# A change to a kernel

A Trainium2 kernel in Tile. Each change is traced through the code before it is run; then its result is given, and at the end why.

## The inputs

From the reference program:

~~~python
D_MODEL = 1024
BATCH = 1
SEQ = 256
DEPTH = 1
CHUNK = 64
D_MIX = D_MODEL
C_CONV = D_MIX // 4
CONV_WIDTH = 31
N_HEADS = 8
HEAD_DIM = 64
D_ATT = N_HEADS * HEAD_DIM
D_Q_LAT = 256
D_KV_LAT = 128
IDX_HEADS = 8
IDX_DIM = 64
TOPK_MAX = 256
Q_BLOCK = 128
C_POOL = D_MIX // 4
POOL_WINDOWS = (2, 4, 8, 16)
POOL_GROUP = C_POOL // 4
N_GROUPS = 4
EXPERTS_PER_GROUP = 8
N_EXPERTS = N_GROUPS * EXPERTS_PER_GROUP
D_EXPERT = 512
MOE_BLOCK = 128
EPS = 1e-6
IN_SPLITS = (C_CONV, C_CONV, D_Q_LAT, D_KV_LAT, IDX_HEADS * IDX_DIM, IDX_DIM, IDX_HEADS, C_POOL)
N_IN = sum(IN_SPLITS)
D_MIX_2 = D_MODEL
GDN_HEADS = 4
GDN_HEAD_DIM = 128
GDN_WIDTH = GDN_HEADS * GDN_HEAD_DIM
SC_WIDTH = D_MIX_2 - GDN_WIDTH
SC_GROUPS = 8
GDN_CONV = 4
SC_CONV = 3
D_FF = -(-8 * D_MODEL // (3 * 256)) * 256
RMS_EPS = 1e-6
L2_EPS = 1e-6
Q_OFF = 0
K_OFF = GDN_WIDTH
V_OFF = 2 * GDN_WIDTH
Z_OFF = 3 * GDN_WIDTH
A_OFF = 4 * GDN_WIDTH
BETA_OFF = A_OFF + GDN_HEADS
SCB_OFF = BETA_OFF + GDN_HEADS
def setup_inputs(seed=0):
    out = dict(first_inputs(seed))
    for name, value in second_inputs(seed + 1).items():
        if name != "x":
            out[name + "_2"] = value
    return out
def setup_inputs(seed=0):
    import zlib
    import numpy as np
    out = dict(_drawn_inputs(seed))
    spreads = {}
    factors = {'norm1_g': 3.602,
     'conv_b': 8.0,
     'conv_ln_g': 7.347,
     'conv_ln_b': 28.91,
     'q_norm_g': 8.0,
     'kv_norm_g': 5.277,
     'pool_scale': 3.126,
     'router_g_b': 64.0,
     'router_e_b': 38.137,
     'norm1_w_2': 5.738,
     'A_log_2': 2.834,
     'gdn_norm_w_2': 194.545,
     'norm2_w_2': 46.238,
     'norm_f_w_2': 7.767,
     'norm2_g': 4.396,
     'dt_bias_2': 3.642}
    for name, (base, spread) in spreads.items():
        noise = np.random.default_rng([zlib.crc32(name.encode()), seed]).standard_normal(out[name].shape)
        drawn = base * np.exp(spread * noise) if base else spread * noise
        out[name] = __import__('jax').numpy.asarray(drawn.astype(out[name].dtype))
    for name, factor in factors.items():
        out[name] = (out[name] * factor).astype(out[name].dtype)
    return out
~~~

## The kernel

This version passes the check below. Parts that the changes do not touch are left out, as marked.

~~~python
from contextlib import ExitStack
import numpy as np
import concourse.bass as bass
import concourse.tile as tile
from concourse import mybir
F32 = mybir.dt.float32
F32R = mybir.dt.float32r
BF = mybir.dt.bfloat16
I32 = mybir.dt.int32
U32 = mybir.dt.uint32
AF = mybir.ActivationFunctionType
OP = mybir.AluOpType
AX = mybir.AxisListType
PSUM = bass.MemoryType.PSUM
D = 1024
EPS = 1e-6
NEG = -1.0e38
GONE = -3.0e38
# ... lines 19 to 25 left out
PCOLS = [("c", 8), ("c2", 8), ("n1g", 8), ("n2g", 8), ("n1w2", 8), ("n2w2", 8), ("fg", 8), ("nf", 8),
         ("mb0", 16), ("mb1", 16), ("mb2", 16), ("ab0", 16), ("ab1", 16), ("ab2", 16), ("pk", 24),
         ("convk", 62), ("convb", 2), ("lng", 2), ("lnb", 2), ("qng", 2), ("kvg", 1),
         ("pscale", 2), ("router", 8 * 36), ("ab", 64), ("cqkv", 48), ("csh", 12)]
BCOLS = [("rbias", 36), ("alog", 4), ("dtb", 4), ("gnw", 128)]
KCOLS = [("ident", 128), ("tri", 128), ("io64", 64), ("io32", 32)]
GCOLS = [("btri", 128), ("bone", 128), ("half", 256), ("ist", 64), ("mk", 64), ("mkT", 64),
         ("m1", 64), ("m1T", 64), ("mT", 5 * 64)]
POFF, NP = _offsets(PCOLS)
BOFF, NB = _offsets(BCOLS)
KOFF, NK = _offsets(KCOLS)
GOFF, NG = _offsets(GCOLS)
def build(tc, A, dbg=None):
    nc = tc.nc
    ctx = ExitStack()
    dbg = dbg or {}
    def tap(name, ap):
        if name in dbg:
            nc.sync.dma_start(dbg[name], ap)
    con = ctx.enter_context(tc.tile_pool(name="con", bufs=1))
    ring = ctx.enter_context(tc.tile_pool(name="ring", bufs=4))
    res = ctx.enter_context(tc.tile_pool(name="res", bufs=1))
    early = ExitStack()
    ring2 = early.enter_context(tc.tile_pool(name="ring2", bufs=3))
    loads, tiles, index = [], {}, {}
    def want(name, shape, parts):
        index[name] = len(loads)
        loads.append((name, shape, parts))
    mw = A["mod_w"].rearrange("(p k) n -> p k n", k=8)
    aw = A["w_ada_2"].rearrange("(p k) n -> p k n", k=8)
    wi = A["w_in"].rearrange("(k p) n -> p k n", p=128)
    wo = A["w_out"].rearrange("(c p) n -> p c n", p=128)
    def mod_loads(name, w, c0):
# ... lines 59 to 76 stand in the diff
        w3e = A["exp_w3"][e].rearrange("(p k) f -> p k f", k=8)
        for k in range(0, 8, 4):
            want(f"w13_{e}_{k}", [128, 2, 4, 512],
                 [((slice(None), 0), w1e[:, k:k + 4]), ((slice(None), 1), w3e[:, k:k + 4])])
        want(f"w2_{e}", [128, 2, 2048],
             [(None, A["exp_w2"][e].rearrange("(h p c) n -> p h (c n)", h=2, c=2))])
    w2i = A["w_in_2"].rearrange("(k p) n -> p k n", p=128)
    BASE2 = dict(k=512, q=0, v=1024, z=1536, c=2568, h=3080, b=2056)
    def in2(n):
        want("w2i_" + n, [128, 8, 512], [(None, w2i[:, :, BASE2[n]:BASE2[n] + 512])])
    def ad(g, k):
        c0 = 2048 * g
        want(f"ada{g}_{k}", [128, 2, 2048], [(None, aw[:, k:k + 2, c0:c0 + 2048])])
    in2("k")
    in2("q")
    in2("v")
    ad(1, 0)
    in2("z")
    ad(1, 2)
    in2("c")
    ad(1, 4)
    in2("h")
    ad(1, 6)
    in2("b")
    for k in range(0, 8, 2):
        ad(2, k)
    wo2 = A["w_out_2"].rearrange("(c p) n -> p c n", p=128)
    for c in (4, 0):
        want(f"wo2_{c}", [128, 4, 1024], [(None, wo2[:, c:c + 4])])
# ... lines 106 to 108 left out
    for f in range(0, 2816, 512):
        n = min(512, 2816 - f)
        want(f"wg_{f}", [128, 8, n], [(None, wga[:, :, f:f + n])])
        want(f"wu_{f}", [128, 8, n], [(None, wup[:, :, f:f + n])])
        want(f"wd_{f}", [128, n // 128, 1024], [(None, wdn[:, f // 128:(f + n) // 128])])
    RING = 7
    nload = [0]
    def pump(upto):
        while nload[0] < min(upto, len(loads)):
# ... lines 118 to 121 left out
            t = rp.tile([128, 4096], F32, name="ring")
# ... lines 123 to 127 left out
            for sub, src in parts:
                dst = v if sub is None else v[sub]
                if len(src.shape) == 3 and len(dst.shape) == 2:
                    dst = dst.rearrange("p (a b) -> p a b", a=src.shape[1])
                nc.sync.dma_start(dst, src)
            tiles[name] = v
            nload[0] += 1
    def get(name):
        pump(index[name] + 1)
        return tiles[name]
# ... lines 138 to 140 left out
    ones = con.tile([128, 32], F32, name="ones")
    nc.gpsimd.memset(ones, 1.0)
    mhalf = con.tile([128, 8], F32, name="mhalf")
    nc.gpsimd.memset(mhalf, -0.5)
    def P(name, i=None, n=1):
        o, w = POFF[name]
        return par[:, o:o + w] if i is None else par[:, o + i:o + i + n]
# ... lines 148 to 153 left out
    ident = K("ident")
    x1T = res.tile([128, 8, 256], F32, name="x1T")
    fs = ExitStack()
    fr = fs.enter_context(tc.tile_pool(name="fr", bufs=1))
    fps = fs.enter_context(tc.tile_pool(name="fps", bufs=1, space=PSUM))
    def bank():
        return fps.tile([128, 512], F32, name="bank", bufs=6)
    def side():
        return fps.tile([128, 512], F32, name="side", bufs=1)
    def f4(name):
        return fr.tile([128, 1024], F32, name=name, tag="f4", bufs=6)
    X = [f4("X") for _ in range(2)]
# ... lines 166 to 170 left out
    nc.scalar.dma_start(brow, A["brow"].to_broadcast([128, NB]))
# ... lines 172 to 174 left out
    nc.vector.tensor_copy(cr, cs[:, :, :, None].to_broadcast([128, 2, 8, 32]))
    def mod_rows(name, which):
        ps = fps.tile([128, 512], F32, name="mod")
        for k in range(8):
            w = get(f"{name}_{k // 2 * 2}")
            for j in range(4):
                nc.tensor.matmul(ps[32 * j:32 * j + 32, :], cr[:, which, k, :], w[:, k % 2, 512 * j:512 * j + 512],
                                 start=(k == 0), stop=(k == 7))
        R = fr.tile([128, 512], F32, name="modR")
        nc.vector.tensor_copy(R, ps)
        return R
    def rsqrt(r, ss, scale):
        nc.vector.tensor_scalar(r, ss, scale, EPS, op0=OP.mult, op1=OP.add)
        nc.gpsimd.tensor_tensor(r, r, mhalf[:, :r.shape[1]], op=OP.pow)
    def row_cols(pool, bk, R):
        pt = bk()
        for b in range(4):
            nc.tensor.transpose(pt[:, 128 * b:128 * b + 128], R[:, 128 * b:128 * b + 128], ident)
        return pt
    def half_cols(pt, h):
        return pt.rearrange("p (b h j x) -> p h j b x", b=4, h=2, j=2)[:, h, :, :, 0]
    def c8(ap):
        return ap.rearrange("p (j b) -> p j b", j=2)
    def acc_start(halves_, name, which):
        for k in range(8):
            w = get(f"{name}_{k // 2 * 2}")
            sc = cs[:, which, k:k + 1]
            for s in range(2):
                r = slice(1024 * s, 1024 * s + 1024)
                acc = halves_[s]
                if k == 0:
                    nc.vector.tensor_scalar(acc, w[:, 0, r], sc, None, op0=OP.mult)
                else:
                    nc.vector.scalar_tensor_tensor(acc, w[:, k % 2, r], sc, acc, op0=OP.mult, op1=OP.add)
        return halves_
    def acc_cols(pool, bk, acc, pk=None):
        ps = bk()
        for j in range(4):
            if pk is None:
                src = acc[j // 2][:, 512 * (j % 2):512 * (j % 2) + 512]
            else:
                src = acc[pk].rearrange("q (p k) -> q k p", k=8)
                src = src[:, 4 * (j % 2):4 * (j % 2) + 4, :]
            nc.tensor.matmul(ps[32 * j:32 * j + 32, :], ones, src, start=True, stop=True)
        R = pool.tile([128, 512], F32, name="modR")
        nc.scalar.activation(R, ps, AF.Copy)
        return row_cols(pool, bk, R)
    def col_sums(pool, bk, items, nq):
        ps = bk()
        left, seen = {}, set()
        for q, _, _ in items:
            left[q] = left.get(q, 0) + 1
# ... lines 227 to 233 left out
        pt = ps[:, 256:512]
        for a in range(2):
            nc.tensor.transpose(pt[:, n * a:n * a + n], sr[:n, 128 * a:128 * a + 128], ident[:n, :n])
        return pt[:, :2 * n].rearrange("p (a q x) -> p a q x", a=2, q=nq)[:, :, :, 0]
    def tok_row(dst, col):
        for a in range(2):
            nc.tensor.transpose(dst[:, 128 * a:128 * a + 128], col[:, a:a + 1].to_broadcast([128, 128]), ident)
    def tools(pool):
        def split(src, a, b):
            v = []
            for n in ("wH", "wL"):
                w = pool.tile([128, 528], F32R, name=n, bufs=3)[:, :a * b]
                v.append(w.rearrange("p (a b) -> p a b", a=a) if a > 1 else w)
            d = [x.rearrange("p a (r c) -> p a r c", c=src.shape[-1]) if len(src.shape) == 4 else x for x in v]
            nc.scalar.activation(d[0], src, AF.Copy)
            nc.vector.tensor_sub(d[1], src, d[0])
            return v
        def prodT(ps, w, c0, h):
            if c0 is not None:
                w = w[:, :, c0:c0 + 128]
            for q in range(0, 8, 4):
                wH, wL = split(w[:, q:q + 4], 4, 128)
                for k in range(4):
                    nc.tensor.matmul(ps, wH[:, k], h[0][:, q + k], start=(q + k == 0), stop=False)
                    nc.tensor.matmul(ps, wL[:, k], h[0][:, q + k], start=False, stop=False)
                for k in range(4):
                    nc.tensor.matmul(ps, wH[:, k], h[1][:, q + k], start=False, stop=(q + k == 7))
        def down(pss, w, h, first, last):
            for k in range(8):
                if k % 4 == 0:
                    wH, wL = split(w[:, 128 * k:128 * k + 512], 1, 512)
                c = slice(128 * (k % 4), 128 * (k % 4) + 128)
                for i, (lw, rh) in enumerate(((wH, h[0]), (wH, h[1]), (wL, h[0]))):
                    nc.tensor.matmul(pss[k // 2][:, 256 * (k % 2):256 * (k % 2) + 256], lw[:, c], rh,
                                     start=first and i == 0 and k % 2 == 0, stop=last and i == 2,
                                     skip_group_check=True)
        return split, prodT, down
    ss1 = fr.tile([128, 2], F32, name="ss1")
    r1 = fr.tile([128, 2], F32, name="r1")
    xh = [f4("xh") for _ in range(2)]
    for a in range(2):
        nc.scalar.activation(xh[a], X[a], AF.Square, accum_out=ss1[:, a:a + 1])
    rsqrt(r1, ss1, 1.0 / D)
    for a in range(2):
        nc.vector.tensor_scalar(xh[a], X[a], r1[:, a:a + 1], None, op0=OP.mult)
    def transposed(src, kk, ps):
        for j in range(2):
            for a in range(2):
                c = 128 * (2 * kk + j)
                nc.tensor.transpose(ps[:, 256 * j + 128 * a:256 * j + 128 * a + 128], src[a][:, c:c + 128], ident)
        return ps
    R0 = mod_rows("mod0", 0)
    for kk in range(4):
        nc.scalar.activation(x1T[:, 2 * kk:2 * kk + 2], transposed(X, kk, bank()), AF.Copy)
    hps = [transposed(xh, kk, bank()) for kk in range(4)]
    pt = row_cols(fr, bank, R0)
    G1 = fr.tile([128, 8], F32, name="G1")
    S1 = fr.tile([128, 8], F32, name="S1")
    nc.vector.tensor_add(c8(G1), half_cols(pt, 1), c8(P("mb0", 8, 8)))
# ... lines 293 to 307 stand in the diff
    for c in range(0, 4, 2):
        ps = bank()
        for j in range(2):
            zT(ps[:, 256 * j:256 * j + 256], wq, 128 * (c + j))
        nc.scalar.activation(qiT[:, c:c + 2], ps, AF.Copy)
    ps = bank()
    zT(ps[:, :256], wk[:, :, None, 0:64].to_broadcast([128, 8, 2, 64]), None)
    nc.scalar.activation(kiT, ps[:, :256], AF.Copy)
    uw = fr.tile([128, 2, 264], F32, name="uw")
    pss = [bank(), bank()]
    for q in range(0, 8, 2):
        wH, wL = split(wk[:, q:q + 2, 64:328], 2, 264)
        for a in (1, 0):
            r = slice(128 * a, 128 * a + 128)
            for k in range(2):
                for i, (hh, rw) in enumerate(((0, wH), (0, wL), (1, wH))):
                    nc.tensor.matmul(pss[a][:, :264], hT[hh][:, q + k, r], rw[:, k],
                                     start=(q + k + i == 0), stop=(q + k + i == 9))
# ... lines 326 to 331 stand in the diff
    for a in (1, 0):
        S = 128 + 128 * a
        rel = {}
        for hp in range(0, 8, 4):
            pss = [bank(), bank()]
            for i in range(2):
                for s in range(2):
                    c = hp // 2 + i
                    nc.tensor.matmul(pss[s][:, 256 * i:256 * i + S],
                                     qiT[64 * s:64 * s + 64, c, 128 * a:128 * a + 128],
                                     kiT[64 * s:64 * s + 64, :S], start=True, stop=True)
            for s in range(2):
                rt = fr.tile([128, 2, 256], F32, name="rel", tag="r2", bufs=3)
                nc.scalar.activation(rt[:, :, :S], pss[s].rearrange("p (a b) -> p a b", a=2)[:, :, :S],
                                     AF.Relu)
                for i in range(2):
                    rel[hp + 2 * i + s] = rt[:, i, :S]
        for n, h in enumerate([0, 2, 1, 3, 4, 6, 5, 7]):
            if n == 0:
                nc.vector.tensor_scalar(acc[:, a, :S], rel[h], uw[:, a, h:h + 1], 0.0, op0=OP.mult, op1=OP.add)
            elif n < 7:
                nc.vector.scalar_tensor_tensor(acc[:, a, :S], rel[h], uw[:, a, h:h + 1], acc[:, a, :S],
                                               op0=OP.mult, op1=OP.add)
            else:
                for q in range(2):
                    V = 128 * a + 64 * q + 64
                    r = slice(64 * q, 64 * q + 64)
                    nc.vector.scalar_tensor_tensor(work[r, a, :V], rel[h][r, :V], uw[r, a, h:h + 1],
                                                   acc[r, a, :V], op0=OP.mult, op1=OP.add)
    tap("score", work)
    wa = get("win_a")
    U = fr.tile([128, 2, 286], F32, name="U")
    nc.gpsimd.memset(U[:, :, 0:30], 0.0)
    sg = fr.tile([128, 2, 256], F32, name="sg", tag="r2", bufs=3)
    psg = bank()
    for j in range(2):
        zT(psg[:, 256 * j:256 * j + 256], wa, 256 + 128 * j)
    nc.scalar.activation(sg, psg, AF.Sigmoid)
    psv = bank()
    for j in range(2):
        zT(psv[:, 256 * j:256 * j + 256], wa, 128 * j)
    nc.vector.tensor_mul(U[:, :, 30:], psv.rearrange("p (a b) -> p a b", a=2), sg)
    V = fr.tile([128, 2, 256], F32, name="V")
    kc = [[P("convk", 31 * j + t) for t in range(31)] for j in range(2)]
    for t in range(31):
        if t == 0:
            nc.scalar.activation(V[:, 1], U[:, 1, 0:256], AF.Identity, bias=P("convb", 1), scale=kc[1][t])
        else:
# ... lines 380 to 438 stand in the diff
        for i in range(2):
            for s in range(2):
                r = slice(64 * s, 64 * s + 64)
                nc.tensor.matmul(pss[s][:, 256 * i:256 * i + 256], wuk[r, c + i, :], qT[r, c + i, :],
                                 start=True, stop=True)
# ... lines 444 to 463 stand in the diff
        for a in (1, 0):
            S = 128 + 128 * a
            Lg[a] = f4("Lg").rearrange("p (h t) -> p h t", h=4)
            for h in range(0, 4, 2):
                ps = bank()
                for j in range(2):
                    nc.tensor.matmul(ps[:, 256 * j:256 * j + S], qaT[hh][:, h + j, 128 * a:128 * a + 128],
                                     kvT[:, :S], start=True, stop=True)
                l2 = Lg[a][:, h:h + 2, :S]
                nc.vector.tensor_add(l2, ps.rearrange("p (a b) -> p a b", a=2)[:, :, :S],
                                     sbias[:, a, None, :S].to_broadcast([128, 2, S]))
                nc.vector.tensor_reduce(mx[:, a, h:h + 2], l2, AX.X, OP.max)
                nc.vector.tensor_scalar(nmx[:, a, h:h + 2], mx[:, a, h:h + 2], -0.125, None, op0=OP.mult)
                for j in range(h, h + 2):
                    nc.scalar.activation(Lg[a][:, j, :S], Lg[a][:, j, :S], AF.Exp, bias=nmx[:, a, j:j + 1],
                                         scale=0.125, accum_out=sm[:, a, j:j + 1])
                nc.vector.reciprocal(sm[:, a, h:h + 2], sm[:, a, h:h + 2])
                for j in range(h, h + 2):
                    nc.vector.tensor_scalar(Lg[a][:, j, :S], Lg[a][:, j, :S], sm[:, a, j:j + 1], None, op0=OP.mult)
        ctxT = f4("ctxT").rearrange("p (h t) -> p h t", h=4)
        for a in (1, 0):
            pc = bank()
            for b in range(a + 1):
                pp = bank()
                for j in range(4):
                    nc.tensor.transpose(pp[:, 128 * j:128 * j + 128], Lg[a][:, j, 128 * b:128 * b + 128], ident)
                pT = fr.tile([128, 512], F32, name="pT", tag="r2", bufs=3)
                if b:
                    nc.vector.tensor_copy(pT, pp)
                else:
                    nc.scalar.activation(pT, pp, AF.Copy)
                nc.tensor.matmul(pc, kvt[:, b], pT, start=(b == 0), stop=(b == a))
            nc.scalar.activation(ctxT[:, :, 128 * a:128 * a + 128], pc.rearrange("p (a b) -> p a b", a=4), AF.Copy)
        ps = bank()
        for j in range(2):
            for s in range(2):
                h = 2 * j + s
                nc.tensor.matmul(ps[64 * s:64 * s + 64, 256 * j:256 * j + 256],
# ... lines 502 to 525 stand in the diff
        else:
            nc.vector.scalar_tensor_tensor(V[:, 0], U[:, 0, t:t + 256], kc[0][t], V[:, 0], op0=OP.mult, op1=OP.add)
    psm = side()
    for j in range(2):
        for q in range(4):
            nc.tensor.matmul(psm[32 * q:32 * q + 32, :256], ones, V[:, j], start=(j == 0), stop=(j == 1))
    mean = fr.tile([128, 256], F32, name="mean", tag="q1", bufs=4)
    nc.scalar.activation(mean, psm[:, :256], AF.Copy, scale=1.0 / 256.0)
    for j in range(2):
        nc.vector.tensor_sub(V[:, j], V[:, j], mean)
    rbv = chan_rsqrt([sq1(V[:, j]) for j in range(2)], 1.0 / 256.0)
    for j in range(2):
        nc.vector.tensor_mul(V[:, j], V[:, j], rbv)
# ... lines 539 to 562 stand in the diff
    nc.vector.scalar_tensor_tensor(G2, G2, 1.0, P("n2g"), op0=OP.add, op1=OP.mult)
    nc.vector.tensor_add(c8(g2), half_cols(pt, 1), c8(P("mb2", 8, 8)))
    nc.vector.tensor_add(G2p, perm_cols(R, 0), P("pk", 8, 8))
    nc.vector.scalar_tensor_tensor(G2p, G2p, 1.0, P("pk", 16, 8), op0=OP.add, op1=OP.mult)
    rw = P("router").rearrange("p (k n) -> p k n", k=8)
    rwG = fr.tile([128, 8, 36], F32, name="rwG", tag="k2")
    nc.vector.tensor_mul(rwG, rw, G2[:, :, None].to_broadcast([128, 8, 36]))
    psb = side()
    for k in range(8):
        nc.tensor.matmul(psb[:, 0:36], S2[:, k:k + 1].to_broadcast([128, 128]), rw[:, k],
                         start=(k == 0), stop=(k == 7))
    rb2 = fr.tile([128, 36], F32, name="rb2")
    nc.vector.tensor_add(rb2, psb[:, 0:36], B("rbias"))
    w0, w1 = get("wout0"), get("wout1")
    po = [bank() for _ in range(4)]
    for n, c in enumerate((6, 7, 0, 1, 2, 3, 4, 5)):
        down(po, (w0 if c < 4 else w1)[:, c % 4], (mixT[0][:, c], mixT[1][:, c]), n == 0, n == 7)
    psl = bank()
    pst = bank()
    for k in range(8):
        nc.vector.scalar_tensor_tensor(x1T[:, k], po[k // 2][:, 256 * (k % 2):256 * (k % 2) + 256], g1[:, k:k + 1],
                                       x1T[:, k], op0=OP.mult, op1=OP.add)
    tap("x1T", x1T)
    tok_sums(pst, [sq1(x1T[:, k]) for k in range(8)])
    r2 = res.tile([128, 2], F32, name="r2")
    rsqrt(r2, pst[:, 0:2], 1.0 / D)
    for k in range(8):
        nc.tensor.matmul(psl[:36, :256], rwG[:, k], x1T[:, k], start=(k == 0), stop=(k == 7))
    lgT = fr.tile([128, 256], F32, name="lgT", tag="q1", bufs=4)[:36]
    nc.vector.tensor_copy(lgT, psl[:36, :256])
    L = res.tile([128, 2, 36], F32, name="L")
    for a in range(2):
        nc.tensor.transpose(psl[:, 256 + 36 * a:292 + 36 * a], lgT[:, 128 * a:128 * a + 128], ident[:36, :36])
        nc.vector.scalar_tensor_tensor(L[:, a], psl[:, 256 + 36 * a:292 + 36 * a], r2[:, a:a + 1], rb2,
                                       op0=OP.mult, op1=OP.add)
    R = mod_rows("ada0", 1)
    pt = row_cols(fr, side, R)
    nc.vector.tensor_add(c8(S3), half_cols(pt, 0), c8(P("ab0", 0, 8)))
    nc.vector.tensor_add(c8(G3), half_cols(pt, 1), c8(P("ab0", 8, 8)))
    nc.vector.scalar_tensor_tensor(G3, G3, 1.0, P("n1w2"), op0=OP.add, op1=OP.mult)
    tap("G3", G3)
    tap("S3", S3)
    tap("G2p", G2p)
    tap("S2p", S2p)
# ... lines 607 to 609 left out
    mps = ms.enter_context(tc.tile_pool(name="mps", bufs=1, space=PSUM))
# ... lines 611 to 613 left out
    for a in range(2):
        for b in range(2):
            ps = mps.tile([128, 512], F32, name="rt", tag=("tr", "gx", "hh", "yy")[2 * a + b])
            for j in range(4):
                nc.tensor.transpose(ps[:, 128 * j:128 * j + 128], x1T[:, 4 * b + j, 128 * a:128 * a + 128], ident)
            dst = xr[:, a, :, 64 * b:64 * b + 64]
            src = ps.rearrange("t (q k) -> t k q", k=8)
            if b:
                nc.vector.tensor_scalar(dst, src, r2[:, a:a + 1], None, op0=OP.mult)
            else:
                nc.scalar.activation(dst, src, AF.Copy, scale=r2[:, a:a + 1])
        nc.scalar.activation(xH[:, a], xr[:, a], AF.Copy)
        nc.gpsimd.tensor_sub(xL[:, a], xr[:, a], xH[:, a])
    gp = mo.tile([128, 2, 8], F32, name="gp")
    nc.gpsimd.memset(gp, -1.0e30)
# ... lines 629 to 638 left out
    nc.vector.tensor_tensor(goh, io32[:, None, 0:4].to_broadcast([128, 2, 4]),
                            gidx[:, :, None].to_broadcast([128, 2, 4]), op=OP.is_equal)
    nc.vector.tensor_scalar(goh, goh, -1.0, 1.0e30, op0=OP.add, op1=OP.mult)
    em = mo.tile([128, 2, 4, 8], F32, name="em")
    nc.vector.tensor_add(em, L[:, :, 4:36].rearrange("p a (g e) -> p a g e", g=4),
                         goh[:, :, :, None].to_broadcast([128, 2, 4, 8]))
# ... lines 645 to 652 left out
    nc.vector.tensor_tensor(oh, io32[:, None, None, :].to_broadcast([128, 2, 2, 32]),
                            eidx[:, :, :, None].to_broadcast([128, 2, 2, 32]), op=OP.is_equal)
# ... lines 655 to 658 left out
    prk = mps.tile([128, 3, 32], F32, name="prk", tag="hh")
# ... lines 660 to 675 left out
    nc.vector.tensor_sub(ex[:, :, 0:4], L[:, :, 0:4], gm[:, :, 0:1].to_broadcast([128, 2, 4]))
# ... lines 677 to 683 left out
    nc.vector.tensor_mul(oh, oh, gt[:, :, 0:2, None].to_broadcast([128, 2, 2, 32]))
    ga = mo.tile([128, 2, 32], F32, name="ga")
    nc.vector.tensor_add(ga, oh[:, :, 0], oh[:, :, 1])
    tap("rk", rk)
    tap("ga", ga)
    io64 = K("io64")
    def overflow(e, b):
# ... lines 691 to 699 left out
        ps = mps.tile([128, 8, 64], F32, name="gxo", tag="gx")
# ... lines 701 to 704 left out
        for k in range(8):
            nc.vector.tensor_scalar(xo[:, k], ps[:, k], G2p[:, k:k + 1], S2p[:, k:k + 1], op0=OP.mult, op1=OP.add)
        py = [mps.tile([128, 512], F32, name=f"yo{s}", tag=("yy", "acc0")[s]) for s in range(2)]
        for q in range(4):
            wt = mo.tile([128, 3, 1024], F32, name="wo")
            for i, n in enumerate(("exp_w1", "exp_w3")):
# ... lines 711 to 713 left out
            ph = mps.tile([128, 2, 64], F32, name="ho", tag="hh")
# ... lines 715 to 724 left out
        for a in range(2):
            nc.tensor.transpose(pm[:64, 128 * a:128 * a + 128], qg[:, a], ident)
        nc.vector.tensor_copy(mt[:64], pm[:64])
        for s in range(2):
            ys = mo.tile([128, 512], F32, name="yso", tag="YS", bufs=2)
            nc.vector.tensor_copy(ys[:64], py[s][:64])
            for j in range(4):
# ... lines 732 to 734 left out
                nc.vector.scalar_tensor_tensor(x1T[:, k], pd, g2[:, k:k + 1], x1T[:, k], op0=OP.mult, op1=OP.add)
# ... lines 736 to 741 left out
    def slots(b):
        Q = mo.tile([128, 2, 4, 64], F32R, name="Q", bufs=2)
        for a in range(2):
            nc.vector.tensor_tensor(Q[:, a], io64[:, None, :].to_broadcast([128, 4, 64]),
                                    rk[:, a, 4 * b:4 * b + 4, None].to_broadcast([128, 4, 64]),
# ... lines 747 to 749 left out
    def gather(b, k0, n):
        Q = Qs[b].rearrange("p a e i -> p a (e i)")
        ps = mps.tile([128, 2, 256], F32, name="gx", tag="gx")
        for k in range(k0, k0 + n):
            m = 0
            for src in (xH, xL):
                for a in range(2):
                    nc.tensor.matmul(ps[:, k - k0], src[:, a, k, :], Q[:, a], start=(m == 0), stop=(m == 3))
# ... lines 758 to 765 left out
    acc = [mps.tile([128, 2, 256], F32, name=f"acc{b}", tag=f"acc{b}") for b in range(4)]
    def hidden(e):
        ps = mps.tile([128, 2, 256], F32, name="hh", tag="hh")
# ... lines 769 to 779 left out
        ps = mps.tile([128, 256], F32, name="tm", tag="tr")
# ... lines 781 to 784 left out
    def act(e, ps):
        sl = mo.tile([128, 256], F32, name="sl", tag="sl", bufs=2)
        nc.scalar.activation(sl, ps[:, 0], AF.Silu)
        at = mo.tile([128, 2, 128], F32, name="at", bufs=2)
        nc.vector.tensor_mul(at, sl.rearrange("p (q c) -> p c q", c=2),
                             ps[:, 1].rearrange("p (q c) -> p c q", c=2))
        pt = mps.tile([128, 2, 128], F32, name="pt", tag="tr")
# ... lines 792 to 798 left out
        ps = mps.tile([128, 512], F32, name="yy", tag="yy")
# ... lines 800 to 821 left out
        ps = hidden(e)
# ... lines 823 to 855 left out
    t2 = ts.enter_context(tc.tile_pool(name="t2", bufs=1))
# ... lines 857 to 861 left out
    def q1(name, n=256):
        return t2.tile([128, 260], F32, name=name, tag="q1", bufs=7)[:, :n]
# ... lines 864 to 872 left out
    split, prodT, down = tools(t2)
    def normed(xT, G, rb, S):
        hH = t2.tile([128, 8, 256], F32R, name="hH")
# ... lines 876 to 898 left out
    ps = zb()
# ... lines 900 to 912 left out
    be = t2.tile([128, 2, 4], F32, name="be")
# ... lines 914 to 923 left out
    s2 = t2.tile([128, 2, 4], F32, name="s2")
# ... lines 925 to 938 left out
    nc.vector.tensor_scalar(be, be, 1.0, None, op0=OP.add)
    nc.vector.reciprocal(be, be)
    be8 = be.rearrange("p a h -> p (a h)")
    ps = gb()
# ... lines 943 to 964 left out
        ps = gb()
# ... lines 966 to 976 left out
        ps = zb()
# ... lines 978 to 1019 left out
        ps = gb()
# ... lines 1021 to 1029 left out
        ps = gb()
# ... lines 1031 to 1037 left out
    pk = gram(raw["k"], raw["k"])
# ... lines 1039 to 1042 left out
    def blocks(lhs, rhs):
        pss = [gb(), gb()]
# ... lines 1045 to 1050 left out
    for dst, src, mk in ((Tm, Lm, "m1"), (TT, LT, "m1T")):
# ... lines 1052 to 1076 left out
        ps = gb()
# ... lines 1078 to 1087 left out
        ps = gb()
# ... lines 1089 to 1128 left out
        ps = gb()
# ... lines 1130 to 1141 left out
        ps = zb()
# ... lines 1143 to 1145 left out
        ps = gb()
# ... lines 1147 to 1176 left out
        ps = gb()
# ... lines 1178 to 1186 left out
        ps = zb()
# ... lines 1188 to 1201 left out
        ps = zb()
# ... lines 1203 to 1207 left out
    pt = acc_cols(t2, gb, acc_start([m4("macc"), m4("macc")], "ada1", 1))
    nc.vector.tensor_add(c8(gt1), half_cols(pt, 0), c8(P("ab1", 0, 8)))
    nc.vector.tensor_add(c8(S4), half_cols(pt, 1), c8(P("ab1", 8, 8)))
    pt = acc_cols(t2, gb, acc_start([m4("macc"), m4("macc")], "ada2", 1))
# ... lines 1212 to 1230 left out
    pss = [zb() for _ in range(4)]
# ... lines 1232 to 1239 left out
    pss = [zb() for _ in range(4)]
# ... lines 1241 to 1280 left out
def _consts():
# ... lines 1282 to 1288 left out
    band = np.zeros((4, 256, 256), np.float64)
    for g, w in enumerate(WINDOWS):
        s = t[:, None]
        band[g] = ((s <= t[None]) & (s > t[None] - w)) / np.minimum(t[None] + 1, w)
        band[g] -= np.eye(256)
    b = np.stack([band[:, :128, :128], band[:, :128, 128:], band[:, 128:, 128:]], 1)
    band = b.transpose(2, 0, 1, 3).astype(np.float32)
    g = {n: np.zeros((128, w), np.float32) for n, w in GCOLS}
    same = p[:, None] // 64 == p[None] // 64
# ... lines 1298 to 1312 left out
def prepare(inputs):
# ... lines 1314 to 1317 left out
    def pk(v):
        return v.reshape(128, -1)
    def cp(v):
# ... lines 1321 to 1325 left out
    cols = dict(c=pk(a["c"]), c2=pk(a["c_2"]), n1g=cp(a["norm1_g"]), n2g=cp(a["norm2_g"]),
                n1w2=cp(a["norm1_w_2"]), n2w2=cp(a["norm2_w_2"]), fg=cp(a["final_g"]), nf=cp(a["norm_f_w_2"]),
                mb0=cp(mb[0]), mb1=cp(mb[1]), mb2=cp(mb[2]), ab0=cp(ab[0]), ab1=cp(ab[1]), ab2=cp(ab[2]),
                pk=np.concatenate([pk(mb[1][D:]), pk(mb[2][:D]), pk(a["norm2_g"])], 1),
                convk=a["conv_k"].T.reshape(2, 128, 31).transpose(1, 0, 2).reshape(128, 62),
                convb=cp(a["conv_b"]), lng=cp(a["conv_ln_g"]), lnb=cp(a["conv_ln_b"]),
                qng=cp(a["q_norm_g"]), kvg=cp(a["kv_norm_g"]), pscale=cp(a["pool_scale"]),
# ... lines 1333 to 1337 left out
    d = dict(
# ... lines 1339 to 1341 left out
        poolw=a["pool_w"].reshape(2, 128, 64).transpose(1, 0, 2),
# ... lines 1343 to 1348 left out
def kernel(**inputs):
# ... lines 1350 to 1353 left out
    A = {n: nc.dram_tensor(n, v.shape, mybir.dt.from_np(v.dtype), kind="ExternalInput").ap()
         for n, v in arrays.items()}
    A["out"] = nc.dram_tensor("out_0_dram", (256, D), F32, kind="ExternalOutput").ap()
# ... lines 1357 to 1360 left out
~~~

## The check

Each version is built for the chip and then run in the instruction-level simulator with its race detector on. The run must end, and the outputs must be finite and agree with the reference within bounds. A version can fail by a data race, a semaphore race, a deadlock, NaN or inf, wrong values, a read of memory that it has not written, or a refusal by the build. The simulator fills memory that was never written with NaN and refuses most reads of bytes that still belong to an earlier tile. Tile gives a tile its slot at its first write; tiles of one tag take their slots in the order in which the code first writes them, while other ready work may be reordered; a deadlock over slots is found when the kernel is built.

## Change 1, to the kernel above

~~~diff
--- before.py
+++ after.py
@@ -59,18 +59,18 @@
         for k in range(0, 8, 2):
             want(f"{name}_{k}", [128, 2, 2048], [(None, w[:, k:k + 2, c0:c0 + 2048])])
     mod_loads("mod0", mw, 0)
+    want("win_c", [128, 8, 384], [(None, wi[:, :, 512:896])])
     want("win_q", [128, 8, 512], [(None, wi[:, :, 896:1408])])
     want("win_k", [128, 8, 328], [(None, wi[:, :, 1408:1736])])
-    want("win_a", [128, 8, 512], [(None, wi[:, :, 0:512])])
-    want("win_c", [128, 8, 384], [(None, wi[:, :, 512:896])])
     want("small", [128, 3712],
          [((slice(None), slice(0, 1024)), A["w_uq"].rearrange("(c p) n -> p c n", p=128)),
           ((slice(None), slice(1024, 1536)), A["w_ukT"]), ((slice(None), slice(1536, 2048)), A["w_uv"]),
           ((slice(None), slice(2048, 2176)), A["poolw"]), ((slice(None), slice(2176, 3712)), A["band"])])
+    want("win_a", [128, 8, 512], [(None, wi[:, :, 0:512])])
     mod_loads("mod1", mw, 2048)
-    mod_loads("mod2", mw, 4096)
     want("wout0", [128, 4, 1024], [(None, wo[:, 0:4])])
     want("wout1", [128, 4, 1024], [(None, wo[:, 4:8])])
+    mod_loads("mod2", mw, 4096)
     mod_loads("ada0", aw, 0)
     for e in range(32):
         w1e = A["exp_w1"][e].rearrange("(p k) f -> p k f", k=8)
@@ -293,15 +293,53 @@
     nc.vector.scalar_tensor_tensor(G1, G1, 1.0, P("n1g"), op0=OP.add, op1=OP.mult)
     nc.vector.tensor_add(c8(S1), half_cols(pt, 0), c8(P("mb0", 0, 8)))
     hT = [fr.tile([128, 8, 256], F32R, name=n) for n in ("hH", "hL")]
+    hf = [f4("hf") for _ in range(2)]
+    fs_ = []
     for k in range(8):
         src = hps[k // 2][:, 256 * (k % 2):256 * (k % 2) + 256]
-        f = fr.tile([128, 256], F32, name="hf", tag="q1", bufs=4)
+        f = hf[k // 4][:, 256 * (k % 4):256 * (k % 4) + 256]
         nc.vector.tensor_scalar(f, src, G1[:, k:k + 1], S1[:, k:k + 1], op0=OP.mult, op1=OP.add)
-        nc.scalar.activation(hT[0][:, k], f, AF.Copy)
-        nc.vector.tensor_sub(hT[1][:, k], f, hT[0][:, k])
+        nc.scalar.activation(hT[0][:, k], src, AF.Identity, bias=S1[:, k:k + 1], scale=G1[:, k:k + 1])
+        fs_.append(f)
+    for k in range(8):
+        (nc.gpsimd if k % 4 > 1 else nc.vector).tensor_sub(hT[1][:, k], fs_[k], hT[0][:, k])
     split, prodT, down = tools(fr)
     def zT(ps, w, c0):
         prodT(ps, w, c0, hT)
+    wc = get("win_c")
+    cqT = fr.tile([128, 2, 256], F32, name="cqT", tag="r2", bufs=3)
+    kvT = fr.tile([128, 256], F32, name="kvT", tag="k1")
+    def tok_sums(ps, sqs):
+        for n, s in enumerate(sqs):
+            for a in range(2):
+                for j in range(2):
+                    nc.tensor.matmul(ps[64 * j:64 * j + 64, a:a + 1], s[:, 128 * a + 64 * j:128 * a + 64 * j + 64],
+                                     ones[:, 0:1], start=(n == 0 and a == 0), stop=(n == len(sqs) - 1),
+                                     skip_group_check=True)
+    def chan_rsqrt(sqs, scale):
+        ps = bank()
+        tok_sums(ps, sqs)
+        r = fr.tile([128, 2], F32, name="cr_r", bufs=2)
+        rsqrt(r, ps[:, 0:2], scale)
+        tok_row(ps[:, 256:512], r)
+        rb = fr.tile([128, 256], F32, name="rb", tag="q1", bufs=4)
+        nc.scalar.activation(rb, ps[:, 256:512], AF.Copy)
+        return rb
+    def sq1(src):
+        s = fr.tile([128, 256], F32, name="sq", tag="q1", bufs=4)
+        nc.scalar.activation(s, src, AF.Square)
+        return s
+    psq = bank()
+    for j in range(2):
+        zT(psq[:, 256 * j:256 * j + 256], wc, 128 * j)
+    rbq = chan_rsqrt([sq1(psq[:, 256 * j:256 * j + 256]) for j in range(2)], 1.0 / 256.0)
+    for j in range(2):
+        nc.vector.scalar_tensor_tensor(cqT[:, j], psq[:, 256 * j:256 * j + 256], P("qng", j), rbq,
+                                       op0=OP.mult, op1=OP.mult)
+    psk = bank()
+    zT(psk[:, :256], wc, 256)
+    rbk = chan_rsqrt([sq1(psk[:, :256])], 1.0 / 128.0)
+    nc.vector.scalar_tensor_tensor(kvT, psk[:, :256], P("kvg"), rbk, op0=OP.mult, op1=OP.mult)
     wq, wk = get("win_q"), get("win_k")
     qiT = f4("qiT").rearrange("p (c t) -> p c t", c=4)
     kiT = fr.tile([128, 256], F32, name="kiT", tag="k1")
@@ -326,6 +364,25 @@
     for a in (1, 0):
         nc.vector.tensor_scalar(uw[:, a, 0:8], pss[a][:, 0:8], float(512.0 ** -0.5), None, op0=OP.mult)
         nc.scalar.activation(uw[:, a, 8:264], pss[a][:, 8:264], AF.Copy)
+    small = get("small")
+    wuq = small[:, 0:1024].rearrange("p (c n) -> p c n", c=2)
+    wuk = small[:, 1024:1536].rearrange("p (c n) -> p c n", c=4)
+    wuv = small[:, 1536:2048]
+    poolw = small[:, 2048:2176].rearrange("p (c n) -> p c n", c=2)
+    band = small[:, 2176:3712].rearrange("p (g b n) -> p g b n", g=4, b=3)
+    qT = f4("qT").rearrange("p (c t) -> p c t", c=4)
+    for c in range(0, 4, 2):
+        ps = bank()
+        for j in range(2):
+            for i in range(2):
+                nc.tensor.matmul(ps[:, 256 * j:256 * j + 256], wuq[:, i, 128 * (c + j):128 * (c + j) + 128],
+                                 cqT[:, i], start=(i == 0), stop=(i == 1))
+        nc.scalar.activation(qT[:, c:c + 2], ps, AF.Copy)
+    kvt = fr.tile([128, 288], F32, name="kvt", tag="k2")[:, :256].rearrange("p (a c) -> p a c", a=2)
+    ps = bank()
+    for a in range(2):
+        nc.tensor.transpose(ps[:, 128 * a:128 * a + 128], kvT[:, 128 * a:128 * a + 128], ident)
+    nc.scalar.activation(kvt, ps[:, :256], AF.Copy)
     work = fr.tile([128, 2, 256], F32, name="work")
     nc.gpsimd.memset(work, NEG)
     acc = fr.tile([128, 2, 256], F32, name="accs", tag="s2")
@@ -380,59 +437,16 @@
             pr = fr.tile([128, 256], F32, name="cp", bufs=2)
             nc.scalar.activation(pr, U[:, 1, t:t + 256], AF.Copy, scale=kc[1][t])
             nc.gpsimd.tensor_add(V[:, 1], V[:, 1], pr)
-    wc = get("win_c")
-    small = get("small")
-    wuq = small[:, 0:1024].rearrange("p (c n) -> p c n", c=2)
-    wuk = small[:, 1024:1536].rearrange("p (c n) -> p c n", c=4)
-    wuv = small[:, 1536:2048]
-    poolw = small[:, 2048:2176].rearrange("p (c n) -> p c n", c=2)
-    band = small[:, 2176:3712].rearrange("p (g b n) -> p g b n", g=4, b=3)
-    cqT = fr.tile([128, 2, 256], F32, name="cqT", tag="r2", bufs=3)
-    kvT = fr.tile([128, 256], F32, name="kvT", tag="k1")
-    def tok_sums(ps, sqs):
-        for n, s in enumerate(sqs):
-            for a in range(2):
-                for j in range(2):
-                    nc.tensor.matmul(ps[64 * j:64 * j + 64, a:a + 1], s[:, 128 * a + 64 * j:128 * a + 64 * j + 64],
-                                     ones[:, 0:1], start=(n == 0 and a == 0), stop=(n == len(sqs) - 1),
-                                     skip_group_check=True)
-    def chan_rsqrt(sqs, scale):
-        ps = bank()
-        tok_sums(ps, sqs)
-        r = fr.tile([128, 2], F32, name="cr_r", bufs=2)
-        rsqrt(r, ps[:, 0:2], scale)
-        tok_row(ps[:, 256:512], r)
-        rb = fr.tile([128, 256], F32, name="rb", tag="q1", bufs=4)
-        nc.scalar.activation(rb, ps[:, 256:512], AF.Copy)
-        return rb
-    def sq1(src):
-        s = fr.tile([128, 256], F32, name="sq", tag="q1", bufs=4)
-        nc.scalar.activation(s, src, AF.Square)
-        return s
-    psq = bank()
-    for j in range(2):
-        zT(psq[:, 256 * j:256 * j + 256], wc, 128 * j)
-    rbq = chan_rsqrt([sq1(psq[:, 256 * j:256 * j + 256]) for j in range(2)], 1.0 / 256.0)
-    for j in range(2):
-        nc.vector.scalar_tensor_tensor(cqT[:, j], psq[:, 256 * j:256 * j + 256], P("qng", j), rbq,
-                                       op0=OP.mult, op1=OP.mult)
-    psk = bank()
-    zT(psk[:, :256], wc, 256)
-    rbk = chan_rsqrt([sq1(psk[:, :256])], 1.0 / 128.0)
-    nc.vector.scalar_tensor_tensor(kvT, psk[:, :256], P("kvg"), rbk, op0=OP.mult, op1=OP.mult)
-    qT = f4("qT").rearrange("p (c t) -> p c t", c=4)
-    for c in range(0, 4, 2):
-        ps = bank()
-        for j in range(2):
-            for i in range(2):
-                nc.tensor.matmul(ps[:, 256 * j:256 * j + 256], wuq[:, i, 128 * (c + j):128 * (c + j) + 128],
-                                 cqT[:, i], start=(i == 0), stop=(i == 1))
-        nc.scalar.activation(qT[:, c:c + 2], ps, AF.Copy)
-    kvt = fr.tile([128, 288], F32, name="kvt", tag="k2")[:, :256].rearrange("p (a c) -> p a c", a=2)
-    ps = bank()
-    for a in range(2):
-        nc.tensor.transpose(ps[:, 128 * a:128 * a + 128], kvT[:, 128 * a:128 * a + 128], ident)
-    nc.scalar.activation(kvt, ps[:, :256], AF.Copy)
+    sbias = fr.tile([128, 2, 256], F32, name="sbias", tag="s2")
+    for n in range(8):
+        for a in (1, 0):
+            S = 128 + 128 * a
+            m8 = fr.tile([128, 8], F32, name="m8", bufs=4)
+            nc.vector.max(m8, work[:, a, :S])
+            nc.vector.match_replace(work[:, a, :S], m8, work[:, a, :S], GONE)
+    for a in (1, 0):
+        S = 128 + 128 * a
+        nc.vector.tensor_scalar(sbias[:, a, :S], work[:, a, :S], -2.0e38, -1.0e30, op0=OP.is_gt, op1=OP.mult)
     qaT = [f4("qaT").rearrange("p (h t) -> p h t", h=4) for _ in range(2)]
     for c in range(0, 4, 2):
         pss = [bank(), bank()]
@@ -444,20 +458,46 @@
         for s in range(2):
             nc.scalar.activation(qaT[c // 2][:, s:s + 3:2, :],
                                  pss[s].rearrange("p (a b) -> p a b", a=2), AF.Copy)
-    sbias = fr.tile([128, 2, 256], F32, name="sbias", tag="s2")
-    for n in range(8):
-        for a in (1, 0):
-            S = 128 + 128 * a
-            m8 = fr.tile([128, 8], F32, name="m8", bufs=4)
-            nc.vector.max(m8, work[:, a, :S])
-            nc.vector.match_replace(work[:, a, :S], m8, work[:, a, :S], GONE)
-    for a in (1, 0):
-        S = 128 + 128 * a
-        nc.vector.tensor_scalar(sbias[:, a, :S], work[:, a, :S], -2.0e38, -1.0e30, op0=OP.is_gt, op1=OP.mult)
     mixT = [fr.tile([128, 8, 256], F32R, name=n, tag=t) for n, t in (("mixH", "hH"), ("mixL", "hL"))]
     def mix_half(c, src):
         nc.scalar.activation(mixT[0][:, c], src, AF.Copy)
         nc.vector.tensor_sub(mixT[1][:, c], src, mixT[0][:, c])
+    g1 = fr.tile([128, 8], F32, name="g1")
+    g2 = res.tile([128, 8], F32, name="g2")
+    S2, G2 = (fr.tile([128, 8], F32, name=n) for n in ("S2", "G2"))
+    S2p, G2p = (res.tile([128, 8], F32, name=n) for n in ("S2p", "G2p"))
+    G3, S3 = (res.tile([128, 8], F32, name=n) for n in ("G3", "S3"))
+    def perm_cols(R, h):
+        pt = side()
+        for j in range(2):
+            for k in range(8):
+                q = 32 * (2 * h + j)
+                nc.tensor.matmul(pt[64 * j:64 * j + 64, k:k + 1], R.rearrange("q (p k) -> q k p", k=8)[:, k, :],
+                                 ident[:, q:q + 1], start=True, stop=True)
+        return pt[:, 0:8]
+    R = mod_rows("mod1", 0)
+    pt = row_cols(fr, side, R)
+    nc.vector.tensor_add(c8(g1), half_cols(pt, 0), c8(P("mb1", 0, 8)))
+    nc.vector.tensor_add(c8(S2), half_cols(pt, 1), c8(P("mb1", 8, 8)))
+    nc.vector.tensor_add(S2p, perm_cols(R, 1), P("pk", 0, 8))
+    for j in range(2):
+        ps = side()
+        for s in range(2):
+            g = 2 * j + s
+            o = ps[64 * s:64 * s + 64, :]
+            u0 = uw[:, 0, 8 + 64 * g:72 + 64 * g]
+            u1 = uw[:, 1, 8 + 64 * g:72 + 64 * g]
+            nc.tensor.matmul(o[:, 0:128], u0, band[:, g, 0], start=True, stop=True)
+            nc.tensor.matmul(o[:, 128:256], u0, band[:, g, 1], start=True, stop=False)
+            nc.tensor.matmul(o[:, 128:256], u1, band[:, g, 2], start=False, stop=True)
+        dT = fr.tile([128, 256], F32, name="dT", tag="q1", bufs=4)
+        nc.scalar.activation(dT, ps[:, :256], AF.Copy)
+        for s in range(2):
+            r = slice(64 * s, 64 * s + 64)
+            nc.tensor.matmul(ps[r, 256:], poolw[r, j, :], dT[r, :], start=True, stop=True)
+        yp = fr.tile([128, 256], F32, name="yp", tag="q1", bufs=4)
+        nc.vector.tensor_scalar(yp, ps[:, 256:], P("pscale", j), None, op0=OP.mult)
+        mix_half(6 + j, yp)
     for hh in range(2):
         Lg = {}
         mx, nmx, sm = (fr.tile([128, 2, 4], F32, name=n, bufs=2) for n in ("mx", "nmx", "sm"))
@@ -502,24 +542,6 @@
                                  wuv[:, 256 * hh + 64 * h:256 * hh + 64 * h + 64], ctxT[:, h], start=True, stop=True)
         for j in range(2):
             mix_half(2 + 2 * hh + j, ps[:, 256 * j:256 * j + 256])
-    for j in range(2):
-        ps = side()
-        for s in range(2):
-            g = 2 * j + s
-            o = ps[64 * s:64 * s + 64, :]
-            u0 = uw[:, 0, 8 + 64 * g:72 + 64 * g]
-            u1 = uw[:, 1, 8 + 64 * g:72 + 64 * g]
-            nc.tensor.matmul(o[:, 0:128], u0, band[:, g, 0], start=True, stop=True)
-            nc.tensor.matmul(o[:, 128:256], u0, band[:, g, 1], start=True, stop=False)
-            nc.tensor.matmul(o[:, 128:256], u1, band[:, g, 2], start=False, stop=True)
-        dT = fr.tile([128, 256], F32, name="dT", tag="q1", bufs=4)
-        nc.scalar.activation(dT, ps[:, :256], AF.Copy)
-        for s in range(2):
-            r = slice(64 * s, 64 * s + 64)
-            nc.tensor.matmul(ps[r, 256:], poolw[r, j, :], dT[r, :], start=True, stop=True)
-        yp = fr.tile([128, 256], F32, name="yp", tag="q1", bufs=4)
-        nc.vector.tensor_scalar(yp, ps[:, 256:], P("pscale", j), None, op0=OP.mult)
-        mix_half(6 + j, yp)
     for t in range(31):
         if t == 0:
             nc.vector.tensor_scalar(V[:, 0], U[:, 0, 0:256], kc[0][t], P("convb", 0), op0=OP.mult, op1=OP.add)
@@ -539,24 +561,6 @@
         yv = fr.tile([128, 256], F32, name="yv", tag="q1", bufs=4)
         nc.scalar.activation(yv, V[:, j], AF.Silu, bias=P("lnb", j), scale=P("lng", j))
         mix_half(j, yv)
-    g1 = fr.tile([128, 8], F32, name="g1")
-    g2 = res.tile([128, 8], F32, name="g2")
-    S2, G2 = (fr.tile([128, 8], F32, name=n) for n in ("S2", "G2"))
-    S2p, G2p = (res.tile([128, 8], F32, name=n) for n in ("S2p", "G2p"))
-    G3, S3 = (res.tile([128, 8], F32, name=n) for n in ("G3", "S3"))
-    def perm_cols(R, h):
-        pt = side()
-        for j in range(2):
-            for k in range(8):
-                q = 32 * (2 * h + j)
-                nc.tensor.matmul(pt[64 * j:64 * j + 64, k:k + 1], R.rearrange("q (p k) -> q k p", k=8)[:, k, :],
-                                 ident[:, q:q + 1], start=True, stop=True)
-        return pt[:, 0:8]
-    R = mod_rows("mod1", 0)
-    pt = row_cols(fr, side, R)
-    nc.vector.tensor_add(c8(g1), half_cols(pt, 0), c8(P("mb1", 0, 8)))
-    nc.vector.tensor_add(c8(S2), half_cols(pt, 1), c8(P("mb1", 8, 8)))
-    nc.vector.tensor_add(S2p, perm_cols(R, 1), P("pk", 0, 8))
     R = mod_rows("mod2", 0)
     pt = row_cols(fr, side, R)
     nc.vector.tensor_add(c8(G2), half_cols(pt, 0), c8(P("mb2", 0, 8)))
~~~

### Trace

1. Hunks in order.
 - Load list: `win_c` moves ahead of `win_q`, `small` ahead of `win_a`, `mod2` behind `wout1` (ring slots).
 - hT: `hf` moves from tag q1 to two tiles of tag f4; hT[0] is computed from PSUM by ScalarE; half of the subtractions go to gpsimd.
 - The latent block (`cqT` r2, `kvT` k1, `tok_sums`, `chan_rsqrt`, `sq1`, `psq`, `psk`) moves ahead of `qiT` and `kiT`.
 - `small`, `qT` (f4) and `kvt` (k2) move ahead of `work`.
 - `sbias` (s2) and top-k move ahead of `qaT`.
 - The mod1 columns and the pooling block (side, q1, mix_half 6 and 7) move ahead of the hh loop.

2. Ring: do the gets still follow the load order? The gets run mod0, `win_c`, `win_q`, `win_k`, `small`, `win_a`, mod1, matching the list. `get("mod2_0")` pumps wout0 and wout1 first. These two are held until `down`, beside four mod2 tiles: six of `RING = 7`. The rule choosing between the two pools is left out; nothing printed contradicts the count.

3. hT: are the operands legal? `nc.scalar.activation(hT[0][:, k], src, AF.Identity, bias=S1..., scale=G1...)` reads PSUM, and the Trainium skill's PSUM page allows that for ScalarE. The gpsimd `tensor_sub` uses `fs_[k]` and hT, both in SBUF. For k=0 and k=7, f is written by the `tensor_scalar` in the first loop and read in the second. Closed by `fs_.append(f)`.

4. Tag f4, bufs=6: X, X, xh, xh, hf, hf fill six slots. `qiT` is the seventh and takes X's slot, whose last read is `transposed(X, kk, bank())`; `qT` is the eighth and takes the other X. Two qaT take the xh slots, read last by `hps`. Lg and Lg take the hf slots, read last by the subtractions; ctxT takes qiT's, read last in the scores. No reader of a vacated slot sits behind its successor.

5. Tag r2, bufs=3: `cqT` is now first, and its last read is the `qT` matmul, ahead of the `rel` tiles in code. In the scores, four rel tiles come per `a`, and the uses release them as before. Fits.

6. Tag q1, bufs=4: sq, sq, rb, sq, rb; each sq is consumed in `tok_sums`. Banks: four `hps`, then `psq` and the chan bank make six; `psk` follows once an hps bank is freed by the hf/hT reads. Fits.

7. Tag k1. `fr` has `bufs=1`, and both `kvT = fr.tile([128, 256], F32, name="kvT", tag="k1")` and `kiT = fr.tile([128, 256], F32, name="kiT", tag="k1")` give no bufs, so one slot. First writes now: kvT by the `scalar_tensor_tensor` from `psk`, then kiT by `nc.scalar.activation(kiT, ps[:, :256], AF.Copy)`. kiT can enter only after kvT's last read. Which read is that? The kvt transposes are early, but the hh loop still has `nc.tensor.matmul(ps[:, ...], qaT[hh][:, h + j, ...], kvT[:, :S], ...)`, through hh=1, a=0, h=2.

8. Can those matmuls run without kiT? The hh loop takes 2·2·2 = 8 logit banks, and each is released by a `tensor_add` reading `sbias`. sbias comes from `work`, written from `rel`, which comes from matmuls reading `kiT[64 * s:64 * s + 64, :S]`. With six banks the seventh logit bank waits for a tensor_add, hence for kiT. Moreover the score banks precede the logit banks in first-write order of that tag, and score matmuls need kiT. So kiT's slot waits for kvT's release, that waits for the logit matmuls, and those wait for kiT. The old order had kiT first, with its last read in the scores, and kvT second: no cycle. This cycle holds under every schedule.

9. Remaining: s2 has `accs` then `sbias`; acc is read last in the final score operation, before sbias. k2: `kvt` is followed by `rwG` after the hh loop. side, one buffer: pt is read by g1 and S2 before `perm_cols`, whose result is consumed before the pooling `ps`. mixH on tag hH is first written in pooling, after the last zT on `wa`. `g2`, `G2`, `S2p` and `perm_cols` are defined before their uses. Each of these closes.

10. Weighing: the only fault found is the single k1 slot, a certain cycle that involves no values. Since a slot deadlock is found at build, it precedes any run-time symptom. The forecast is a deadlock.

Verdict before the run: it deadlocks (chance of passing: 3 in 100).

### Result

The version deadlocked.

~~~text
DeadlockException: Deadlock detected!
Tile kiT_371 (needed by I-537, InstActivation from kernel.py::353) is waiting for a slot of tag 'k1' of pool 'fr' (bufs=1); all of that tag's slots are held by kvT_234.
Tile wH_748 (needed by I-750, InstActivation from kernel.py::248) is waiting for a slot of tag 'wH' (without tag= or offset=, a tile's tag is its name) of pool 'fr' (bufs=3); all of that tag's slots are held by wH_700, wH_716, wH_732.
Tile mixH_992 (needed by I-1083, InstActivation from kernel.py::463) is waiting for a slot of tag 'hH' of pool 'fr' (bufs=1); all of that tag's slots are held by hH_205.
Tile ring_2616 (needed by I-2617, InstDMACopy from kernel.py::132) is waiting for a slot of tag 'ring' (without tag= or offset=, a tile's tag is its name) of pool 'ring2' (bufs=3); all of that tag's slots are held by ring_1349, ring_2600, ring_2613.
Tile modR_1812 (needed by I-1813, InstTensorCopy from kernel.py::184) is waiting for a slot of tag 'modR' (without tag= or offset=, a tile's tag is its name) of pool 'fr' (bufs=1); all of that tag's slots are held by modR_1393.
Tile ring_2561 (needed by I-2562, InstDMACopy from kernel.py::132) is waiting for a slot of tag 'ring' (without tag= or offset=, a tile's tag is its name) of pool 'ring' (bufs=4); all of that tag's slots are held by ring_1351, ring_2550, ring_609, ring_694.
If the tiles on a line above must be live at the same time, raise bufs= for their tag or give some of them another tag.
  line 1361, in kernel: with tile.TileContext(nc, schedule_with_timeline_sim=True) as tc:
~~~

## Trying a fix

Steps 7 and 8 found this: `kiT_371` waits at I-537 for the one slot of 'k1' held by `kvT_234`. Both must be live together, so `kiT` needs another slot; the four of q1 have room there. The wH, mixH, ring and modR lines follow from that wait.

~~~diff
--- before.py
+++ after.py
@@ -343,5 +343,5 @@
     wq, wk = get("win_q"), get("win_k")
     qiT = f4("qiT").rearrange("p (c t) -> p c t", c=4)
-    kiT = fr.tile([128, 256], F32, name="kiT", tag="k1")
+    kiT = fr.tile([128, 256], F32, name="kiT", tag="q1", bufs=4)
     for c in range(0, 4, 2):
         ps = bank()
~~~

`kiT` has the shape of the q1 tiles, so no space is added. It follows sq, sq, rb, sq, rb, all released before the scores, and leaves three q1 slots until its last score matmul. The next users, `dT` and `yp`, come later. `kvT` then has k1 alone. What remains is a second fault behind the first; the counts of f4, r2, banks and ring loads show none. Chance of passing: 88 in 100.

The patched version passed the check.

The pass bears the cause out: with `kiT` off k1 the build ends, and the waits for wH, mixH, ring and modR go with it. The patched version was not run on a chip. The patch cures the fault and keeps the change's order; it gives up one q1 slot to `kiT` until the scores end. The forecast's ring count rested on the left-out choice of pool.

## Why change 1 failed

The deciding rule is that a tile takes its slot at its first write and keeps it until its last access, and that tiles of one tag take slots in the order of the code. The first write and the order are in the check's statement; the message shows `kvT_234` still holding the slot for which `kiT_371` waits. Before the change `kiT` was written first and last read in the scores, so `kvT` could follow it in the one slot without any wait on a later tile.

On a chip. The build stops while the instructions are being ordered, so no program exists and nothing reaches a chip.

The trace in hindsight. The forecast was right. Steps 7 and 8 decided it, with the tag, both first writes and the last read of kvT. Step 4 is true as far as it goes, but its account of Lg and ctxT covers hh=0 only. At hh=1 two more Lg and a ctxT are written, which makes sixteen f4 tiles in the printed lines: X, X, xh, xh, hf, hf, qiT, qT, two qaT, Lg, Lg, ctxT, Lg, Lg, ctxT. The slots of qT, of the first qaT and of the first Lg pair are free for them by then, since their last reads come earlier in the code. Step 2 rested on the left-out pool choice; the patched version built with the same load list and passed, so neither count hid a second fault.

To carry over. When a block is moved ahead of another, list every tile in it that shares a tag with a tile it now precedes, and count the tag's slots. Where the later tile can enter only after the earlier one is released, as always with one slot, check that no access of the earlier tile depends on the later tile.
